# A change to a kernel

A Trainium2 kernel in Tile. Each change is traced through the code before it is run; then its result is given, and at the end why.

## The inputs

From the reference program:

~~~python
D_MODEL = 1024
BATCH = 1
SEQ = 512
DEPTH = 1
N_MEM = 256
A_HEADS = 4
A_HEAD_DIM = 64
A_V_DIM = 2 * A_HEAD_DIM
B_GROUPS = ((128, 1), (512, 4), (2048, 16))
B_HEADS_PER_GROUP = 4
B_HEAD_DIM = 128
C_HEADS = 4
C_HEAD_DIM = 128
N_BRANCHES = 3
BRANCH_WIDTH = 512
D_FF = -(-8 * D_MODEL // (3 * 256)) * 256
Q_BLOCK = 128
EPS = 1e-6
ALIBI_MAX_BIAS = 8.0
A_QK_COLS = A_HEADS * 2 * A_HEAD_DIM
A_V_COLS = A_HEADS * A_V_DIM
B_COLS = len(B_GROUPS) * B_HEADS_PER_GROUP * B_HEAD_DIM
C_Q_COLS = C_HEADS * C_HEAD_DIM
IN_SIZES = (A_QK_COLS, A_QK_COLS, A_V_COLS, B_COLS, B_COLS, B_COLS, C_Q_COLS)
D_IN = sum(IN_SIZES)
DEPTH_2 = 2
CHUNK = 64
D_MIX = D_MODEL
D_A = D_MIX // 2
D_B = D_MIX - D_A
HGRN_KDIM = 128
HGRN_HEADS = D_A // HGRN_KDIM
HGRN_VDIM = D_A // HGRN_HEADS
POOL_WINDOWS = (2, 4, 8, 16)
POOL_GROUPS = len(POOL_WINDOWS)
POOL_CH = D_B // POOL_GROUPS
D_IN_2 = 4 * D_A + D_B
D_FF_2 = ((8 * D_MODEL // 3) + 127) // 128 * 128
XA_HEADS = 4
def setup_inputs(seed=0):
    out = dict(first_inputs(seed))
    for name, value in second_inputs(seed + 1).items():
        if name != "x":
            out[name + "_2"] = value
    return out
def setup_inputs(seed=0):
    import zlib
    import numpy as np
    out = dict(_drawn_inputs(seed))
    spreads = {}
    factors = {'b_gate': 8.0,
     'a_q_norm': 4.396,
     'a_k_norm': 4.758,
     'a_lambda_k1': 8.0,
     'a_lambda_q2': 8.0,
     'a_subln': 4.902,
     'b_q_norm': 8.0,
     'b_k_norm': 8.0,
     'mem_norm': 8.0,
     'c_q_norm': 8.0,
     'c_k_norm': 8.0,
     'norm_ffn': 2.847,
     'xa_norm_2': 5.387,
     'mem_norm_2': 3.686,
     'ffn2_norm_2': 4.833}
    for name, (base, spread) in spreads.items():
        noise = np.random.default_rng([zlib.crc32(name.encode()), seed]).standard_normal(out[name].shape)
        drawn = base * np.exp(spread * noise) if base else spread * noise
        out[name] = __import__('jax').numpy.asarray(drawn.astype(out[name].dtype))
    for name, factor in factors.items():
        out[name] = (out[name] * factor).astype(out[name].dtype)
    return out
~~~

## The kernel

This version passes the check below. Parts that the changes do not touch are left out, as marked.

~~~python
from contextlib import ExitStack
import numpy as np
import concourse.bass as bass
import concourse.tile as tile
from concourse import mybir
F32 = mybir.dt.float32
F32R = mybir.dt.float32r
U32 = mybir.dt.uint32
I32 = mybir.dt.int32
U8 = mybir.dt.uint8
AF = mybir.ActivationFunctionType
ALU = mybir.AluOpType
AX = mybir.AxisListType
T, D, F, M = 512, 1024, 2816, 256
FT = F // 128
EPS = 1e-6
NEG = -1.0e30
FGROUPS = ((0, 8), (8, 8), (16, 6))
POOLW = (2, 4, 8, 16)
COLS = [
    ("norm_mix", 8), ("mem_norm", 8), ("norm_ffn", 8), ("b_gate", 24),
    ("a_q_norm", 1), ("a_k_norm", 1), ("a_subln", 1), ("b_q_norm", 1), ("b_k_norm", 1),
# ... lines 23 to 27 left out
COL = {}
NCOL = 0
# ... lines 30 to 32 left out
def wstat(w):
    k, m = w.shape
    return np.ascontiguousarray(
        w.reshape(k // 128, 128, m // 128, 128).transpose(2, 1, 0, 3)
    ).reshape(m // 128, 128, k)
def wmov(w):
    k, m = w.shape
    return np.ascontiguousarray(w.reshape(k // 128, 128, m).transpose(1, 0, 2)).reshape(128, -1)
def layout(i):
    a = {}
    perm = np.arange(T).reshape(128, 4).T.reshape(-1)
    x = i["x"][0]
    a["x"] = np.ascontiguousarray(x[perm].T).reshape(8, 128, T)
    a["mem"] = np.ascontiguousarray(i["mem"][0].T).reshape(8, 128, M)
    a["mem2"] = np.ascontiguousarray(i["mem_2"][0].T).reshape(8, 128, M)
    cols = np.zeros((128, NCOL), np.float32)
    for n, w in COLS:
        v = np.asarray(i[n], np.float32).reshape(-1)
        if v.size == 64:
            v = np.concatenate([v, v])
        cols[:, COL[n]:COL[n] + w] = v.reshape(w, 128).T
    a["cols"] = cols
    w = i["w_in"][0]
    aq, ak, av, bq, bk, bv, cq = np.split(w, np.cumsum([512, 512, 512, 1536, 1536, 1536]).tolist(), axis=1)
    units = []
    for h in range(4):
        s = slice(h * 128, h * 128 + 128)
        units.append(wmov(np.concatenate([aq[:, s], ak[:, s], av[:, s]], 1)))
    for j in range(4):
        for g in range(3):
            s = slice(g * 512 + j * 128, g * 512 + j * 128 + 128)
            units.append(wmov(np.concatenate([bq[:, s], bk[:, s], bv[:, s]], 1)))
    a["units"] = np.stack(units)
    a["wcq"] = wmov(cq)
    wm = i["w_mem_kv"][0]
    a["wck"], a["wcv"] = wmov(wm[:, :512]), wmov(wm[:, 512:])
    a["wgate"] = wstat(i["w_gate"][0])
    a["wbranch"] = np.stack([wstat(i["w_branch"][0, g]) for g in range(3)])
    a["wout"] = wstat(i["w_out"][0])
    a["w1"] = np.stack([wstat(i["w_ffn_gate"][0])] + [wstat(i[f"ffn{n}_w1_2"][l]) for l in range(2) for n in (1, 2)])
    a["w3"] = np.stack([wstat(i["w_ffn_up"][0])] + [wstat(i[f"ffn{n}_w3_2"][l]) for l in range(2) for n in (1, 2)])
    a["w2"] = np.stack([wstat(i["w_ffn_down"][0])] + [wstat(i[f"ffn{n}_w2_2"][l]) for l in range(2) for n in (1, 2)])
    wi = i["w_in_2"]
    a["wmix"] = np.stack([wstat(np.concatenate([wi[l][:, :1024], wi[l][:, 1536:]], 1)) for l in range(2)])
    a["wmixi"] = np.stack([wmov(wi[l][:, 1024:1536]) for l in range(2)])
    a["wpool"] = np.ascontiguousarray(i["pool_w_2"].transpose(0, 2, 1, 3)).reshape(2, 128, 512)
    a["wout2"] = np.stack([wstat(i["w_out_2"][l]) for l in range(2)])
    a["xwq"] = np.stack([wstat(i["xa_wq_2"][l]) for l in range(2)])
    a["xwk"] = np.stack([wstat(i["xa_wkv_2"][l][:, :1024]) for l in range(2)])
    a["xwv"] = np.stack([np.stack([wmov(i["xa_wkv_2"][l][:, 1024 + 512 * c:1536 + 512 * c]) for c in range(2)]) for l in range(2)])
    a["xwo"] = np.stack([wstat(i["xa_wo_2"][l]) for l in range(2)])
    a.update(constants())
    return a
def constants():
    s = np.arange(128)
    tok = lambda r, ss: 4 * ss + r
    delta = np.arange(-3, 4)
    dist = np.abs(4 * (s[None, None, :] - s[:, None, None]) + delta[None, :, None]).astype(np.float32)
    dist = dist.reshape(128, 896)
    ba = np.zeros((4, 128, 896), np.float32)
    for h in range(4):
        ba[h] = -(np.float32(2.0 ** (-8.0 * (h + 1) / 4)) * dist)
    bb = np.zeros((4, 128, 896 + 256), np.float32)
    ds = np.abs(s[None, :] - s[:, None])
    sl = np.exp2(-8.0 * np.arange(1, 13, dtype=np.float32) / 12).astype(np.float32)
    for j in range(4):
        bb[j][:, :896] = np.where(dist <= 64, -(sl[j] * dist), np.float32(NEG))
        d4 = (4 * ds).astype(np.float32)
        bb[j][:, 896:1024] = np.where(ds <= 64, -(sl[4 + j] * d4), np.float32(NEG))
        bb[j][:, 1024:] = np.where(ds % 4 == 0, -(sl[8 + j] * d4), np.float32(NEG))
    mk = np.zeros((128, 7, 64), np.float32)
    for n in range(7):
        h = 1 << n
        t = np.arange(128).reshape(-1, 2 * h)[:, h:].reshape(-1)
        m = (s[:, None] // (2 * h) == t[None, :] // (2 * h)) & (s[:, None] % (2 * h) < h)
        mk[:, n] = m
    ci = np.zeros((128, 64), np.float32)
    for j, w in enumerate(POOLW):
        ci[:, j * 16:(j + 1) * 16] = (np.float32(1.0) / np.minimum(np.arange(1, 17), w).astype(np.float32))[None]
    return {
        "bias_a": ba, "bias_b": bb, "masks": mk.reshape(128, 448), "cinv": ci,
        "ident": np.eye(128, dtype=np.float32),
    }
class Job:
    def __init__(self, gen):
        self.gen, self.done, self.res = gen, False, None
    def step(self):
        try:
            return next(self.gen)
        except StopIteration as e:
            self.done, self.res = True, e.value
            return 0.0
class Jobs:
    def __init__(self, tc):
        self.tc, self.queue, self.late, self.tails = tc, [], [], []
        self.due = self.since = 0.0
    def add(self, gen):
        j = Job(gen)
        self.queue.append(j)
        return j
    def defer(self, after, gen):
        j = Job(gen)
        self.late.append([after, j])
        return j
    def step(self):
        if self.late and (self.late[0][0] <= 0 or not self.queue):
            j = self.late.pop(0)[1]
            while not j.done:
                j.step()
            return 0.0
        if not self.queue:
            return None
        j = self.queue[0]
        t = j.step()
        if j.done:
            self.queue.pop(0)
        for l in self.late:
            l[0] -= t
        return t
    def pump(self, us):
        self.due += us
        while self.due > 0:
            t = self.step()
            if t is None:
                self.due = 0.0
                return
            self.due -= t
    def need(self, *jobs):
        for j in jobs:
            while not j.done:
                self.step()
    def tail(self, gen):
        j = Job(gen)
        self.tails.append(j)
        return j
    def step_tails(self):
        if self.tails:
            with self.tc.high_priority(offset=TP):
                self.tails[0].step()
            if self.tails[0].done:
                self.tails.pop(0)
    def finish(self, scale=1.0):
        while self.tails:
            self.step_tails()
            self.pump(scale)
    def weave(self, gen, scale=1.0):
        while True:
            try:
                with self.tc.high_priority(offset=HP):
                    gap = next(gen)
            except StopIteration as e:
                return e.value
            self.since += gap
            if self.since >= 1.0:
                self.since = 0.0
                self.step_tails()
            self.pump(gap * scale)
class Builder:
    def __init__(self, ctx, tc, t, out, dbg=None, plan=None):
        self.tc, self.nc, self.t, self.out, self.dbg = tc, tc.nc, t, out, dbg or {}
        p = lambda name, bufs, **k: ctx.enter_context(tc.tile_pool(name=name, bufs=bufs, **k))
        PS = bass.MemoryType.PSUM
        self.const = p("const", 1)
        self.wpool = p("wpool", 3)
        self.s4 = p("s4", S4)
        self.wk = p("wk", 2)
        self.st = p("st", 4)
        self.jobs = Jobs(tc)
        self.plan, self.used, self.fetched = plan, [], []
        self.keep = p("dram", 1, space=bass.MemoryType.DRAM).tile([2, 8, 128, 512], F32, name="keep")
        self.pmm = p("pmm", NMM, space=PS)
        self.po = p("po", NPO, space=PS)
        self.ps = p("ps", NPS, space=PS)
    def pair(self, name):
        return self.s4.tile([128, 2, 512], F32R, tag="s4", name=name)
    def f4(self, name, shape=(128, 1024)):
        return self.s4.tile(list(shape), F32, tag="s4", name=name)
    def r4(self, name, shape=(128, 1024)):
        return self.s4.tile(list(shape), F32R, tag="s4", name=name)
    def zt(self, name):
        return self.wk.tile([128, 1024], F32, tag="z", name=name, bufs=NZ)
    def ptile(self, name, shape):
        return self.wk.tile(list(shape), F32R, tag="pt", name=name, bufs=NPT)
    def f2(self, name, n=512):
        return self.wk.tile([128, 528], F32, tag="f2", name=name, bufs=NF2)[:, :n]
    def stat(self, name, n=16):
        return self.st.tile([128, n], F32, tag="stat", name=name, bufs=16)
    def astat(self, name):
        return self.st.tile([128, 16], F32, tag="astat", name=name, bufs=8)
    def bank(self, name, n=512):
        return self.pmm.tile([128, n], F32, tag="mm", name=name)
    def sbank(self, name, n=512):
        return self.ps.tile([128, n], F32, tag="ps", name=name)
    def col(self, name, i=0):
        c = COL[name] + i
        return self.cols[:, c:c + 1]
    def split(self, hi, lo, src, scale=None):
        nc = self.nc
        if scale is None:
            nc.scalar.copy(hi, src)
            nc.vector.tensor_tensor(lo, src, hi.bitcast(F32), op=ALU.subtract)
        else:
            nc.scalar.activation(hi, src, AF.Copy, scale=scale)
            nc.vector.scalar_tensor_tensor(lo, src, scale, hi.bitcast(F32), op0=ALU.mult, op1=ALU.subtract)
    def mm3(self, out, ah, al, bh, bl, start, stop):
        mm = self.nc.tensor.matmul
        mm(out, ah, bh, start=start, stop=False)
        mm(out, ah, bl, start=False, stop=False)
        mm(out, al, bh, start=False, stop=stop)
    def wload(self, name, *idx, cols=None):
        key = (name, idx, cols)
        self.used.append(key)
        if self.plan is None:
            return self.wfetch(key)
        n = len(self.used)
        assert self.plan[n - 1] == key
        while len(self.fetched) < min(n + AHEAD, len(self.plan)):
            self.fetched.append(self.wfetch(self.plan[len(self.fetched)]))
        return self.fetched[n - 1]
    def wfetch(self, key):
        name, idx, cols = key
        src = self.t[name]
        for i in idx:
            src = src[i]
        if cols:
            src = src[:, cols[0]:cols[1]]
        n = src.shape[-1]
        raw = self.wpool.tile([128, 1024], F32, tag="wraw", name="wraw", bufs=WRAW)
        hi = self.wpool.tile([128, 1024], F32R, tag="whi", name="whi", bufs=WHL)
        lo = self.wpool.tile([128, 1024], F32R, tag="wlo", name="wlo", bufs=WHL)
        self.nc.sync.dma_start(out=raw[:, :n], in_=src)
        self.split(hi[:, :n], lo[:, :n], raw[:, :n])
        return hi, lo
    def rsqrt(self, y, v, n):
        nc = self.nc
        h = self.stat("rs_h")[:, :n]
        t = self.stat("rs_t")[:, :n]
        nc.vector.tensor_scalar(h, v, -0.5, None, op0=ALU.mult)
        nc.vector.tensor_scalar(y.bitcast(U32), v.bitcast(U32), 1, None, op0=ALU.logical_shift_right)
        nc.vector.tensor_scalar(y.bitcast(I32), y.bitcast(I32), -1, 0x5F3759DF, op0=ALU.mult, op1=ALU.add)
        for _ in range(3):
            nc.vector.tensor_tensor(t, y, y, op=ALU.mult)
            nc.vector.tensor_tensor(t, t, h, op=ALU.mult)
            nc.vector.scalar_tensor_tensor(y, t, 1.5, y, op0=ALU.add, op1=ALU.mult)
    def colsum_rsqrt(self, sq, nt, ones):
        ps = self.sbank("ms")
        self.colsum(ps, 0, sq, nt, ones)
        return self.mean_rsqrt(ps, nt)[:, :nt]
    def colsum(self, ps, c, sq, nt, ones):
        for b in range(nt):
            self.nc.tensor.matmul(ps[:, c + b:c + b + 1], sq[:, b * 128:(b + 1) * 128], ones, start=True, stop=True)
    def mean_rsqrt(self, ps, n):
        v = self.stat("ms_v")[:, :n]
        self.nc.vector.tensor_scalar(v, ps[:, :n], EPS, None, op0=ALU.add)
        r = self.st.tile([128, 8], F32, tag="rt", name="rt", bufs=6)
        self.rsqrt(r[:, :n], v, n)
        return r
    def bcast(self, r, nt):
        nc = self.nc
        ps = self.sbank("bc")
        for b in range(nt):
            nc.tensor.matmul(ps[:, b * 128:(b + 1) * 128], r[:, b:b + 1].to_broadcast([128, 128]), self.ident,
                             start=True, stop=True)
        o = self.wk.tile([128, 512], F32, tag="rb", name="rb", bufs=2)
        nc.scalar.copy(o[:, :nt * 128], ps[:, :nt * 128])
        return o
    def sumsq(self, xs, n, add=None):
        nc = self.nc
        add = add or nc.gpsimd
        acc = self.f2("acc", n)
        for k in range(8):
            if k == 0:
                nc.scalar.activation(acc, xs[k], AF.Square)
            else:
                s = self.f2("sq")[:, :n]
                nc.scalar.activation(s, xs[k], AF.Square)
                add.tensor_tensor(acc, acc, s, op=ALU.add)
        return acc
    def gained(self, xs, norm, off, n=512):
        hs = []
        if n == 512:
            for k in range(8):
                h = self.pair(f"h{k}")
                self.split(h[:, 0], h[:, 1], xs[k], self.col(norm, off + k))
                hs.append((h[:, 0], h[:, 1]))
        else:
            for k in range(0, 8, 2):
                h = self.s4.tile([128, 2, 2, n], F32R, tag="s4", name=f"m{k}")
                for e in range(2):
                    self.split(h[:, e, 0], h[:, e, 1], xs[k + e], self.col(norm, off + k + e))
                    hs.append((h[:, e, 0], h[:, e, 1]))
        return hs
    def prep(self, xs, norm, off=0):
        h = self.gained(xs, norm, off)
        r = self.colsum_rsqrt(self.sumsq(xs, 512), 4, self.onesD)
        return h, r, self.bcast(r, 4)
    def gemm_fm(self, out, w, hs, order=None, base=0, start=True, stop=True):
        order = order or range(len(hs))
        wh, wl = w
        for n, k in enumerate(order):
            s = slice((base + k) * 128, (base + k + 1) * 128)
            self.mm3(out, wh[:, s], wl[:, s], hs[k][0], hs[k][1],
                     start=start and n == 0, stop=stop and n == len(order) - 1)
    def gemm_steps(self, out, w, hs, order=None, **kw):
        order = list(order or range(len(hs)))
        for n, k in enumerate(order):
            if n:
                yield out.shape[-1] * 3 / 2400
            self.gemm_fm(out, w, hs, order=[k], start=n == 0, stop=n == len(order) - 1, **kw)
    def gemm_tm(self, outs, wsrc, n, hs):
        mm = self.nc.tensor.matmul
        step = 2
        for k0 in range(0, 8, step):
            wh, wl = self.wload(*wsrc, cols=(k0 * n, (k0 + step) * n))
            for tt, o in enumerate(outs):
                for k in range(k0, k0 + step):
                    c = slice((k - k0) * n, (k - k0 + 1) * n)
                    ts = slice(tt * 128, tt * 128 + 128)
                    mm(o, hs[k][0][:, ts], wh[:, c], start=k == 0, stop=False)
                    mm(o, hs[k][0][:, ts], wl[:, c], start=False, stop=False)
                    mm(o, hs[k][1][:, ts], wh[:, c], start=False, stop=k == 7)
                yield n * step * 3 / 2400
    def load_x(self):
        xs = self.xtiles("x")
        for k in range(8):
            self.nc.sync.dma_start(out=xs[k], in_=self.t["x"][k])
        return xs
    def xtiles(self, name):
        ts = [self.f4(name, (128, 2, 512)) for _ in range(4)]
        return [ts[k // 2][:, k % 2] for k in range(8)]
    def dump(self, name, aps):
        if name in self.dbg:
            for n, ap in enumerate(aps):
                self.nc.sync.dma_start(out=self.dbg[name][n], in_=ap)
    def setup(self):
        nc, t = self.nc, self.t
        c = self.const
        self.ident = c.tile([128, 128], F32, name="ident")
        self.cols = c.tile([128, NCOL], F32, name="cols")
        nc.scalar.dma_start(out=self.cols, in_=t["cols"])
        nc.scalar.dma_start(out=self.ident, in_=t["ident"])
        self.cinv = c.tile([128, 64], F32, name="cinv")
        self.masks = c.tile([128, 576], U8, name="masks")
        self.ones = c.tile([128, 128], F32, name="ones")
        nc.vector.memset(self.ones, 1.0)
        self.onesD = c.tile([128, 1], F32, name="onesD")
        nc.vector.memset(self.onesD, 1.0 / D)
        self.ones128 = c.tile([128, 1], F32, name="ones128")
        nc.vector.memset(self.ones128, 1.0 / 128)
        self.one = self.ones[:, 0:1]
        d = c.tile([128, 48], F32, name="derived")
        self.gqa, self.gsub, self.gqb, self.gqc, self.nlam = (d[:, n:n + 1] for n in range(5))
        nc.vector.tensor_scalar(self.gqa, self.col("a_q_norm"), 64 ** -0.5, None, op0=ALU.mult)
        nc.vector.tensor_scalar(self.gsub, self.col("a_subln"), 0.8, None, op0=ALU.mult)
        nc.vector.tensor_scalar(self.gqb, self.col("b_q_norm"), 128 ** -0.5, None, op0=ALU.mult)
        nc.vector.tensor_scalar(self.gqc, self.col("c_q_norm"), 128 ** -0.5, None, op0=ALU.mult)
        self.bgh = c.tile([128, 24], F32, name="bgh")
        b = COL["b_gate"]
        nc.vector.tensor_scalar(self.bgh, self.cols[:, b:b + 24], 0.5, None, op0=ALU.mult)
        self.hnh = c.tile([128, 8], F32, name="hnh")
        b = COL["hgrn_norm_2"]
        nc.vector.tensor_scalar(self.hnh, self.cols[:, b:b + 8], 0.5, None, op0=ALU.mult)
        self.d = d
    def setup_lam(self):
        nc, d = self.nc, self.d
        l = COL["a_lambda_q1"]
        pr = d[:64, 8:10]
        nc.vector.tensor_tensor(pr[:, 0:1], self.cols[:64, l:l + 1], self.cols[:64, l + 1:l + 2], op=ALU.mult)
        nc.vector.tensor_tensor(pr[:, 1:2], self.cols[:64, l + 2:l + 3], self.cols[:64, l + 3:l + 4], op=ALU.mult)
        ps = self.sbank("lam")
        nc.tensor.matmul(ps[:, :2], self.ones[:64], pr, start=True, stop=True)
        nc.scalar.activation(d[:, 10:12], ps[:, :2], AF.Exp)
        nc.vector.tensor_scalar(self.nlam, d[:, 10:11], d[:, 11:12], 0.2, op0=ALU.subtract, op1=ALU.add)
        nc.vector.tensor_scalar(self.nlam, self.nlam, -1.0, None, op0=ALU.mult)
    def setup_lb(self):
        nc = self.nc
        nc.scalar.dma_start(out=self.cinv, in_=self.t["cinv"])
        mk = self.f2("mk", 448)
        nc.scalar.dma_start(out=mk, in_=self.t["masks"])
        nc.vector.tensor_copy(self.masks[:, :448], mk)
        nc.vector.tensor_copy(self.masks[:, 448:], self.ident)
        c = self.const.tile([128, 12, 4], F32, name="lbt")
        l = COL["lb_logits_2"]
        a0, a1 = self.cols[:, l:l + 4], self.cols[:, l + 4:l + 8]
        mx, e0, e1, s, r, lb, om, ln1, ln2, g, df, w = (c[:, n] for n in range(12))
        tt, ts, act = nc.vector.tensor_tensor, nc.vector.tensor_scalar, nc.scalar.activation
        tt(mx, a0, a1, op=ALU.max)
        tt(e0, a0, mx, op=ALU.subtract)
        tt(e1, a1, mx, op=ALU.subtract)
        act(e0, e0, AF.Exp)
        act(e1, e1, AF.Exp)
        tt(s, e0, e1, op=ALU.add)
        nc.vector.reciprocal(r, s)
        tt(e0, e0, r, op=ALU.mult)
        tt(e1, e1, r, op=ALU.mult)
        tt(lb, e0, e1, op=ALU.add)
        tt(lb, lb, e0, op=ALU.subtract)
        ts(om, lb, -1.0, 1.0, op0=ALU.mult, op1=ALU.add)
        for src, dst in ((lb, ln1), (om, ln2)):
            ts(g, src, 0.0, NEG, op0=ALU.is_le, op1=ALU.mult)
            ts(w, src, 2.0 ** -60, None, op0=ALU.max)
            act(dst, w, AF.Ln)
            tt(dst, dst, g, op=ALU.add)
        tt(df, ln2, ln1, op=ALU.subtract)
        self.om, self.lnlb, self.lnom, self.lndf = om, ln1, ln2, df
    def ffn(self, xs, idx, norm, off, rscale):
        nc = self.nc
        h, _, rb = self.prep(xs, norm, off)
        for f0, nf in FGROUPS:
            g = []
            for f in range(f0, f0 + nf):
                pg, pu = self.bank("pg"), self.bank("pu")
                self.gemm_fm(pg, self.wload("w1", idx, f), h)
                self.gemm_fm(pu, self.wload("w3", idx, f), h)
                tg, s, tu, pr = self.f2("tg"), self.f2("sg"), self.f2("tu"), self.f2("pr")
                nc.vector.tensor_tensor(tg, pg, rb, op=ALU.mult)
                nc.scalar.activation(s, tg, AF.Silu)
                nc.vector.tensor_tensor(tu, pu, rb, op=ALU.mult)
                nc.gpsimd.tensor_tensor(pr, s, tu, op=ALU.mult)
                gp = self.pair("g")
                self.split(gp[:, 0], gp[:, 1], pr)
                g.append((gp[:, 0], gp[:, 1]))
            for d in range(8):
                p = self.bank("pd")
                self.gemm_fm(p, self.wload("w2", idx, d, cols=(f0 * 128, (f0 + nf) * 128)), g)
                nc.vector.scalar_tensor_tensor(xs[d], p, rscale, xs[d], op0=ALU.mult, op1=ALU.add)
    def headnorm(self, R, nseg, w):
        nc = self.nc
        sq = self.f4("sqr")
        n = nseg * w
        nc.gpsimd.tensor_tensor(sq[:, :n], R, R, op=ALU.mult)
        v = self.stat("hn_v")[:, :nseg]
        nc.vector.tensor_reduce(v, sq[:, :n].rearrange("p (a b) -> p a b", a=nseg), axis=AX.X, op=ALU.add)
        nc.vector.tensor_scalar(v, v, 1.0 / w, EPS, op0=ALU.mult, op1=ALU.add)
        f = self.stat("hn_f")[:, :nseg]
        self.rsqrt(f, v, nseg)
        r3 = R.rearrange("p (a b) -> p a b", a=nseg)
        nc.vector.tensor_tensor(r3, r3, f[:, :, None].to_broadcast([128, nseg, w]), op=ALU.mult)
    def unit(self, u, h, r, gq, gk, seg, whole=False):
        nc = self.nc
        b = [self.bank("pu", 384) for _ in range(4)]
        yield from self.gemm_tm(b, ("units", u), 384, h)
        R = self.f4("R", (128, 4, 256))
        v = self.wk.tile([128, 512], F32, tag="vf", name="vf", bufs=NVF) if whole else self.pair("v")
# ... lines 477 to 503 left out
    def unit_res(self, job):
        self.jobs.need(job)
        late, v = job.res
        self.jobs.need(late)
        return late.res[0], late.res[1], v
# ... lines 509 to 529 left out
    def staged(self, n, *stages):
        for t in range(n + len(stages) - 1):
            for i in range(len(stages) - 1, -1, -1):
                if 0 <= t - i < n:
                    yield stages[i](t - i)
    def attn_a(self, hd, u):
# ... lines 536 to 539 left out
        po = self.po.tile([128, 512], F32, tag="po", name="po")
# ... lines 541 to 561 left out
        def turn(r):
            z = zs.pop(r)
            if r % 2 == 0:
                pts[r // 2] = self.ptile("pt", (128, 2, 4, 256))
            pt, c = pts[r // 2], slice(r % 2 * 128, r % 2 * 128 + 128)
            tr = self.sbank("tr")
            for kt in range(4):
                ks = slice(kt * 128, kt * 128 + 128)
                nc.tensor.transpose(tr[:, ks], z[:, ks], self.ident)
            self.split(pt[:, 0, :, c], pt[:, 1, :, c], tr.rearrange("p (a b) -> p a b", a=4))
            return 1.0
        def pv(r):
            if r % 2 == 0:
                return 0.0
            qs = slice((r - 1) * 128, (r + 1) * 128)
            pt = pts.pop(r // 2)
            for kt in range(4):
                ks = slice(kt * 128, kt * 128 + 128)
                self.mm3(po[:, qs], v[:, 0, ks], v[:, 1, ks], pt[:, 0, kt], pt[:, 1, kt], kt == 0, kt == 3)
            return 1.0
        yield from self.staged(4, scores, turn, pv)
        return self.jobs.tail(self.unit_rms_fm([po], "oa", [self.gsub]))
    def attn_b(self, j, us):
        nc = self.nc
# ... lines 586 to 589 left out
        po = self.po.tile([128, 512], F32, tag="po", name="po")
# ... lines 591 to 611 left out
        def turn(r):
# ... lines 613 to 616 left out
            p2 = p2s[r] = self.wk.tile([128, 256], F32, tag="pt2", name="pt2", bufs=3)
# ... lines 618 to 640 left out
        yield from self.staged(4, scores, turn, pv)
        o = self.pair("ob")
        self.split(o[:, 0], o[:, 1], po)
        return o[:, 0], o[:, 1]
    def attn_mem(self, score, pvs, sc=None):
# ... lines 646 to 669 left out
        def tail():
# ... lines 671 to 678 left out
            for vt in pvs:
                po = self.po.tile([128, 512], F32, tag="po", name="po")
                for mt in range(2):
                    self.mm3(po, vt[mt][0], vt[mt][1], pt[:, 0, mt], pt[:, 1, mt], mt == 0, mt == 1)
                o = self.pair("om")
                self.split(o[:, 0], o[:, 1], po)
                outs.append((o[:, 0], o[:, 1]))
            return outs
        return self.jobs.tail(tail())
    def load_mem(self, src):
        ms = []
        for k in range(0, 8, 4):
            m = self.f4("mem", (128, 4, 256))
            for e in range(4):
                self.nc.sync.dma_start(out=m[:, e], in_=src[k + e])
                ms.append(m[:, e])
        return ms
    def gate_pre(self, g, d, h, rb, th):
        pg = self.bank("pg")
        wg = self.wload("wgate", g * 8 + d)
        yield from self.gemm_steps(pg, wg, h)
        tg = self.f2("tg")
        self.nc.vector.tensor_tensor(tg, pg, rb, op=ALU.mult)
        self.nc.scalar.activation(th, tg, AF.Tanh, bias=self.bgh[:, g * 8 + d:g * 8 + d + 1], scale=0.5)
        yield 0.64
# ... lines 704 to 718 left out
    def block1(self):
# ... lines 720 to 727 left out
        K = self.f4("K", (128, 2, 512))
# ... lines 729 to 756 left out
        for e in range(2):
            R = self.f4("Rq", (128, 2, 512))
# ... lines 759 to 767 left out
        def attn_c(i):
# ... lines 769 to 775 left out
            def score(out, qt):
                qs = slice(qt * 128, qt * 128 + 128)
                self.mm3(out, cq[:, 0, qs], cq[:, 1, qs], kp[:, 0, ko:ko + 256], kp[:, 1, ko:ko + 256], True, True)
            vs = slice(i * 128, i * 128 + 128)
            return (yield from self.attn_mem(score, [[(v[:, 0, vs], v[:, 1, vs]) for v in cv]]))
        oc, oa, ob = [], [], []
        jc = [J.weave(attn_c(i), GC) for i in range(4)]
        acc = [self.f4("acc", (128, 2, 512)) for _ in range(4)]
# ... lines 784 to 786 left out
        for n in range(4):
# ... lines 788 to 796 left out
            gates(2, 2 * n + 1, oc, True)
            oa.append(J.weave(self.attn_a(n, u), GA))
        ubs[2] = unit_b(2)
        ths, ga, pre = [], iter(range(8)), iter(range(8))
        def th_next():
            d = next(pre)
            if d % 2 == 0:
                self.tp = self.f4("th", (128, 2, 512))
            ths.append(self.tp[:, d % 2])
            J.add(self.gate_pre(1, d, h, rb, ths[d]))
        for j in range(4):
            if j == 0:
                J.finish(GA)
                oa = [a.res[0] for a in oa]
            for _ in range((3, 2, 3, 0)[j]):
                gates(0, next(ga), oa, False)
            if j == 3:
                th_next()
# ... lines 815 to 819 left out
            else:
                for _ in range(4):
                    th_next()
            ob.append(J.weave(self.attn_b(j, us), GB))
        self.dump("oa", [a[0].bitcast(F32) for a in oa])
        self.dump("ob", [a[0].bitcast(F32) for a in ob])
        self.dump("oc", [a[0].bitcast(F32) for a in oc])
        ah = []
        for d in range(8):
            J.need(gates(1, d, ob, False, ths[d] if d < len(ths) else None))
            p = self.pair("ah")
            self.split(p[:, 0], p[:, 1], acc[d // 2][:, d % 2])
            ah.append((p[:, 0], p[:, 1]))
        xn = self.xtiles("xn")
        for d in range(8):
            xo = self.f2("xo")
            nc.sync.dma_start(out=xo, in_=t["x"][d])
            p = self.bank("po")
            self.gemm_fm(p, self.wload("wout", d), ah)
            v = lambda a: a.rearrange("p (r s) -> p r s", r=4)
            nc.vector.scalar_tensor_tensor(xn[d].rearrange("p (s r) -> p r s", r=4), v(p), 0.5, v(xo),
                                           op0=ALU.mult, op1=ALU.add)
        return xn
    def mix(self, xs, l):
# ... lines 844 to 848 left out
        Q = [self.f4("Q") for _ in range(2)]
        Z = [self.f4("Z") for _ in range(2)]
        P = [None, None]
# ... lines 852 to 856 left out
        L = [self.f4("L") for _ in range(2)]
        K = [self.f4("K") for _ in range(2)]
# ... lines 859 to 866 left out
        P = Z
        for e in range(2):
            act(K[e], K[e], AF.Exp, scale=-1.0)
        if l == 1:
# ... lines 871 to 876 left out
            for e, c, s, n in hs:
                nc.vector.tensor_scalar(P[e][:, s], P[e][:, s], self.lnom[:, n:n + 1], self.lnlb[:, n:n + 1],
                                        op0=ALU.add, op1=ALU.max)
                nc.vector.tensor_scalar(K[e][:, s], K[e][:, s], self.om[:, n:n + 1], None, op0=ALU.mult)
            for e in range(2):
                tt(P[e], P[e], L[e], op=ALU.add)
        J = self.jobs
        V, G, ob = [None] * 2, [None] * 2, [None] * 4
        def values():
            b = [self.bank("pi") for _ in range(4)]
            yield from self.gemm_tm(b, ("wmixi", l), 512, h)
            for n in range(4):
                if n % 2 == 0:
                    V[n // 2] = self.f4("V", (128, 2, 512))
                nc.scalar.mul(V[n // 2][:, n % 2], b[n], r[:, n:n + 1])
        def gate(m):
            if m % 2 == 0:
                G[m // 2] = self.f4("G")
            p = self.bank("pg")
            wg = self.wload("wmix", l, 8 + m)
            yield from self.gemm_steps(p, wg, h)
            tg, th = self.f2("tg"), self.f2("th")
            tt(tg, p, rb, op=ALU.mult)
            act(th, tg, AF.Tanh, scale=0.5)
            stt(G[m // 2][:, (m % 2) * 512:(m % 2 + 1) * 512], th, 1.0, tg, op0=ALU.add, op1=ALU.mult)
            yield 0.64
# ... lines 903 to 906 left out
        def pool(j):
# ... lines 908 to 928 left out
            def late():
                p = self.bank("pp")
                ws = slice(j * 128, j * 128 + 128)
                self.mm3(p, wp[:, 0, ws], wp[:, 1, ws], yp[:, 0], yp[:, 1], True, True)
                o = self.pair("ob")
                self.split(o[:, 0], o[:, 1], p, self.col("pool_scale_2", l * 4 + j))
                ob[j] = (o[:, 0], o[:, 1])
                yield 0.7
            return J.defer(8.0, late())
# ... lines 938 to 946 left out
        jkv = J.add(self.mem_kv(l, jm))
        oa = []
        for e in range(2):
            oa.append(J.weave(self.hgrn(e, Q[e], K[e], P[e], V, G, l, jv, jg), GH))
        return oa, ob, jkv
    def mix_out(self, oa, ob, l):
        nc, J = self.nc, self.jobs
        pre = []
        def begin():
            for d in range(NPRE):
                p, w = self.bank("pd"), self.wload("wout2", l, d)
                pre.append((p, w))
                for c in range(0, 4, 2):
                    self.gemm_fm(p, w, [None] * 4 + ob, order=(4 + c, 5 + c), start=c == 0, stop=False)
                    yield 1.3
        J.add(begin())
        J.finish(GF)
        J.need(*J.queue)
        o = [a for j in oa for a in j.res] + ob
        xs = self.xtiles("x")
        for d in range(8):
# ... lines 968 to 979 left out
    def hgrn(self, e, q, k, P, V, Gs, l, jv, jg):
        nc = self.nc
        act, tt = nc.scalar.activation, nc.vector.tensor_tensor
        S = self.f4("S")
        nc.gpsimd.memset(S, 0.0)
        AT = self.zt("AT").rearrange("p (a b) -> p a b", a=8)
# ... lines 986 to 998 left out
        def halves(a, hs):
            v = a.rearrange("p (g c) -> p g c", c=2 * hs)
            return v[:, :, :hs], v[:, :, hs:]
        X = self.f4("X1", (128, 1, 512)), self.f4("X2", (128, 2, 512))
        for n in range(9):
# ... lines 1004 to 1017 left out
            if n < 8:
                G_ = 1024 // (2 * hs)
                nc.gpsimd.tensor_tensor(Sl, Sl, Pr[:, :, hs - 1:hs].to_broadcast([128, G_, hs]), op=ALU.add)
                tt(Pr, Pr, Pl[:, :, hs - 1:hs].to_broadcast([128, G_, hs]), op=ALU.add)
            ps = self.sbank("lv")
            if n < 7:
                for b in range(8):
                    c = slice(b * 64, b * 64 + 64)
                    mm(ps[:, c], ks[:, b * 128:b * 128 + 128], eq[:, c])
                    yield 1 / 8
                at = AT.rearrange("p a (g c) -> p a g c", c=2 * hs)[:, :, :, hs:]
                mk = self.masks[:, None, n * 64:(n + 1) * 64].to_broadcast([128, 8, 64])
                nc.vector.copy_predicated(at, mk.rearrange("p a (g c) -> p a g c", c=hs),
                                          ps.rearrange("p (a g c) -> p a g c", a=8, c=hs))
            elif n == 7:
                for b in range(4):
                    s = slice(b * 128, b * 128 + 128)
                    mm(ps[:, s], ek[:, s], eq[:, s])
                    yield 1 / 4
                nc.scalar.copy(X[0][:, 0], ps)
            else:
                for c in range(2):
                    if c:
                        ps = self.sbank("lv")
                    for b in range(2):
                        s, ts = slice(c * 256 + b * 128, c * 256 + b * 128 + 128), slice(c * 256, c * 256 + 256)
                        mm(ps[:, b * 256:(b + 1) * 256], ek[:, s], eq[:, ts])
                        yield 1 / 4
                    nc.scalar.copy(X[1][:, c], ps)
        def tail():
            self.jobs.need(jv)
            pos = [self.po.tile([128, 512], F32, tag="po", name="po"), self.sbank("po1")]
            for c, po in enumerate(pos):
                vs = slice((2 * e + c) * 128, (2 * e + c + 1) * 128)
                for b in range(4):
                    bs = slice(b * 128, b * 128 + 128)
                    x1 = slice((2 * c + b // 2) * 128, (2 * c + b // 2 + 1) * 128)
                    src = [(b, AT[:, 4 * c + b])]
                    if b % 2:
                        src.append((b - 1, X[0][:, 0, x1]))
                    if b >= 2:
                        for n in range(2):
                            src.append((n, X[1][:, c, n * 256 + (b - 2) * 128:n * 256 + (b - 1) * 128]))
                    for n, (sb, a) in enumerate(src):
                        nc.tensor.matmul(po[:, bs], V[sb // 2][:, sb % 2, vs], a, start=n == 0, stop=n == len(src) - 1)
            n = l * 4 + 2 * e
            self.jobs.need(*jg[2 * e:2 * e + 2])
            return (yield from self.unit_rms_fm(pos, "oh", [self.hnh[:, n + c:n + c + 1] for c in range(2)],
                                                [Gs[e][:, c * 512:(c + 1) * 512] for c in range(2)]))
        return self.jobs.tail(tail())
    def mem_stats(self):
        nc = self.nc
        mem = self.load_mem(self.t["mem2"])
        r = self.colsum_rsqrt(self.sumsq(mem, M), 2, self.onesD)
        self.rm2 = self.const.tile([128, 2], F32, name="rm2")
        nc.vector.tensor_copy(self.rm2, r[:, :2])
        self.rmb2 = self.const.tile([128, 256], F32, name="rmb2")
        nc.vector.tensor_copy(self.rmb2, self.bcast(r, 2)[:, :256])
    def mem_prep(self, l):
        mem = self.load_mem(self.t["mem2"])
        yield 0.0
        return self.gained(mem, "mem_norm_2", l * 8, M)
    def mem_kv(self, l, jm):
        nc, t = self.nc, self.t
        mg = jm.res
        ks = []
        for m in range(8):
            if m % 2 == 0:
                kp = self.pair("xk")
            p = self.bank("pk", 256)
            wk = self.wload("xwk", l, m)
            yield from self.gemm_steps(p, wk, mg)
            tk = self.f2("tk", 256)
            nc.vector.tensor_tensor(tk, p, self.rmb2, op=ALU.mult)
            c = slice((m % 2) * 256, (m % 2) * 256 + 256)
            self.split(kp[:, 0, c], kp[:, 1, c], tk)
            ks.append((kp[:, 0, c], kp[:, 1, c]))
            yield 0.32
        vs = [[None, None], [None, None]]
        for c in range(2):
            b = [self.bank("pv") for _ in range(2)]
            yield from self.gemm_tm(b, ("xwv", l, c), 512, mg)
            for mt in range(2):
                v = self.pair("xv")
                self.split(v[:, 0], v[:, 1], b[mt], self.rm2[:, mt:mt + 1])
                vs[mt][c] = v
        return ks, vs
    def xattn(self, xs, kv, l):
        nc, t = self.nc, self.t
        ks, vs = kv
        h = self.gained(xs, "xa_norm_2", l * 8)
        r = self.colsum_rsqrt(self.sumsq(xs, 512), 4, self.onesD)
        sc = self.st.tile([128, 4], F32, tag="sc", name="sc", bufs=2)
        nc.vector.tensor_scalar(sc, r, 1.0 / 16, None, op0=ALU.mult)
        J = self.jobs
        def query(m):
            p = self.bank("pq")
            wq = self.wload("xwq", l, m)
            yield from self.gemm_steps(p, wq, h)
            q = self.pair("xq")
            self.split(q[:, 0], q[:, 1], p)
            yield 0.64
            return q
        jq = [J.add(query(m)) for m in range(8)]
        J.pump(15.0)
        os = []
        for i in range(4):
            J.need(*jq[2 * i:2 * i + 2])
            qs = [j.res for j in jq[2 * i:2 * i + 2]]
            def score(out, qt, qs=qs, i=i):
                s = slice(qt * 128, qt * 128 + 128)
                for c in range(2):
                    self.mm3(out, qs[c][:, 0, s], qs[c][:, 1, s], ks[2 * i + c][0], ks[2 * i + c][1], c == 0, c == 1)
            pvs = []
            for c in range(2):
                o = slice((i % 2) * 256 + c * 128, (i % 2) * 256 + c * 128 + 128)
                pvs.append([(vs[mt][i // 2][:, 0, o], vs[mt][i // 2][:, 1, o]) for mt in range(2)])
            os.append(J.weave(self.attn_mem(score, pvs, sc), GX))
        J.finish()
        os = [o for j in os for o in j.res]
        for d in range(8):
            p = self.bank("pd")
            self.gemm_fm(p, self.wload("xwo", l, d), os)
            nc.vector.tensor_tensor(xs[d], p, xs[d], op=ALU.add)
    def final(self, xs):
        nc = self.nc
        r = self.colsum_rsqrt(self.sumsq(xs, 512), 4, self.onesD)
        rb = self.bcast(r, 4)
        for k in range(8):
            y = self.f2("y")
            nc.vector.scalar_tensor_tensor(y, xs[k], self.col("final_norm_2", k), rb, op0=ALU.mult, op1=ALU.mult)
            nc.sync.dma_start(out=self.out[k], in_=y)
    def run(self, phases="all"):
        self.setup()
        if phases in ("all", "b1"):
            xs = self.block1()
        else:
            xs = self.load_x()
        self.setup_lb()
        self.mem_stats()
        self.dump("x1", xs)
        if phases == "b1":
            return self.final(xs)
        self.ffn(xs, 0, "norm_ffn", 0, 1.0)
        self.dump("x2", xs)
        if phases == "ffn":
            return self.final(xs)
        for l in range(2):
            self.ffn(xs, 1 + 2 * l, "ffn1_norm_2", l * 8, 0.5)
            self.dump(f"f1_{l}", xs)
            oa, ob, jkv = self.mix(xs, l)
            xs = self.mix_out(oa, ob, l)
            self.dump(f"mix_{l}", xs)
            self.xattn(xs, jkv.res, l)
            self.dump(f"xa_{l}", xs)
            self.ffn(xs, 2 + 2 * l, "ffn2_norm_2", l * 8, 0.5)
            self.dump(f"f2_{l}", xs)
        self.final(xs)
S4 = 27
NVF = 4
NZ = 3
NPT = 2
NF2 = 7
WRAW = 3
WHL = 3
AHEAD = 3
NMM, NPS, NPO = 4, 3, 1
TL = True
JM = 7
HP, TP = 0, 0
NPRE, GF = 3, 2.0
H0, H1 = 1.0, 1.0
GA, GB, GC, GH, GX = 3, 3.5, 1.5, 5, 2.5
class Planned(Exception):
    pass
def build(nc, arrays, phases="all", dbg=()):
    import concourse.bacc as bacc
    def trace(nc, plan):
        t = {}
        for n, a in arrays.items():
            t[n] = nc.dram_tensor(f"in_{n}_dram", a.shape, mybir.dt.from_np(a.dtype), kind="ExternalInput").ap()
        out = nc.dram_tensor("out_0_dram", (8, 128, T), F32, kind="ExternalOutput").ap()
        dt = {n: nc.dram_tensor(f"dbg_{n}", (k, 128, T), F32, kind="ExternalOutput").ap() for n, k in dbg}
        with tile.TileContext(nc, schedule_with_timeline_sim=TL) as tc, ExitStack() as ctx:
            b = Builder(ctx, tc, t, out, dt, plan)
            b.run(phases)
            if plan is None:
                raise Planned(b.used)
    try:
        trace(bacc.Bacc("TRN2", target_bir_lowering=False, num_devices=1), None)
    except Planned as e:
        plan = e.args[0]
    trace(nc, plan)
def kernel(**inputs):
    import concourse.bacc as bacc
    from concourse.bass_utils import run_bass_kernel_spmd
    arrays = layout({k: np.asarray(v) for k, v in inputs.items()})
    nc = bacc.Bacc("TRN2", target_bir_lowering=False, num_devices=1)
    build(nc, arrays)
    res = run_bass_kernel_spmd(nc, [{f"in_{n}_dram": a for n, a in arrays.items()}], core_ids=[0])
    o = res.results[0]["out_0_dram"]
    return np.ascontiguousarray(o.reshape(D, T).T).reshape(1, T, D)
~~~

## The check

Each version is built for the chip and then run in the instruction-level simulator with its race detector on. The run must end, and the outputs must be finite and agree with the reference within bounds. A version can fail by a data race, a semaphore race, a deadlock, NaN or inf, wrong values, a read of memory that it has not written, or a refusal by the build. The simulator fills memory that was never written with NaN and refuses most reads of bytes that still belong to an earlier tile. Tile gives a tile its slot at its first write; tiles of one tag take their slots in the order in which the code first writes them, while other ready work may be reordered; a deadlock over slots is found when the kernel is built.

## Change 1, to the kernel above

~~~diff
--- before.py
+++ after.py
@@ -194,7 +194,7 @@
         PS = bass.MemoryType.PSUM
         self.const = p("const", 1)
         self.wpool = p("wpool", 3)
-        self.s4 = p("s4", S4)
+        self.s4 = p("s4", 1)
         self.wk = p("wk", 2)
         self.st = p("st", 4)
         self.jobs = Jobs(tc)
@@ -204,11 +204,12 @@
         self.po = p("po", NPO, space=PS)
         self.ps = p("ps", NPS, space=PS)
     def pair(self, name):
-        return self.s4.tile([128, 2, 512], F32R, tag="s4", name=name)
+        return self.slot(name, (128, 2, 512), F32R)
+    def slot(self, name, shape, dtype):
+        tag = TAGS.get(name, "s4")
+        return self.s4.tile(list(shape), dtype, tag=tag, name=name, bufs=SLOTS[tag])
     def f4(self, name, shape=(128, 1024)):
-        return self.s4.tile(list(shape), F32, tag="s4", name=name)
-    def r4(self, name, shape=(128, 1024)):
-        return self.s4.tile(list(shape), F32R, tag="s4", name=name)
+        return self.slot(name, shape, F32)
     def zt(self, name):
         return self.wk.tile([128, 1024], F32, tag="z", name=name, bufs=NZ)
     def ptile(self, name, shape):
@@ -317,7 +318,7 @@
                 hs.append((h[:, 0], h[:, 1]))
         else:
             for k in range(0, 8, 2):
-                h = self.s4.tile([128, 2, 2, n], F32R, tag="s4", name=f"m{k}")
+                h = self.slot(f"m{k}", (128, 2, 2, n), F32R)
                 for e in range(2):
                     self.split(h[:, e, 0], h[:, e, 1], xs[k + e], self.col(norm, off + k + e))
                     hs.append((h[:, e, 0], h[:, e, 1]))
@@ -1173,10 +1174,12 @@
             self.ffn(xs, 2 + 2 * l, "ffn2_norm_2", l * 8, 0.5)
             self.dump(f"f2_{l}", xs)
         self.final(xs)
-S4 = 27
-NVF = 4
+S4, SO, SR = 20, 5, 3
+SLOTS = {"s4": S4, "o": SO, "r": SR}
+TAGS = dict.fromkeys(("oa", "ob", "om", "oh", "g", "ah"), "o") | dict.fromkeys(("R", "sqr"), "r")
+NVF = 3
 NZ = 3
-NPT = 2
+NPT = 1
 NF2 = 7
 WRAW = 3
 WHL = 3
~~~

### Trace

1. The hunks in order.
 - `self.s4 = p("s4", S4)` becomes `p("s4", 1)`. The pool default drops to 1 and each tile now gives its own `bufs`.
 - `pair`, `f4` and the new `slot` choose a tag by name: `TAGS.get(name, "s4")` with `bufs=SLOTS[tag]`. `r4` is removed.
 - In `gained`, the `m{k}` tiles go through `slot`, with the same shape and dtype.
 - Constants: `S4` 27 to 20, new `SO` = 5 and `SR` = 3, `NVF` 4 to 3, `NPT` 2 to 1. `TAGS` sends oa, ob, om, oh, g and ah to tag "o", and R and sqr to tag "r".
 - No semaphore, PSUM tag or index is edited.

2. Space. Every tile here is 1024 four-byte elements per partition, so 4 KiB. Before: 27 × 4 = 108 KiB. After: (20 + 5 + 3) × 4 = 112 KiB, which is 4 KiB more. The `pt` tag holds `(128, 2, 4, 256)`, 2048 elements or 8 KiB, and loses one slot. The `vf` tag holds 512 elements, 2 KiB, and loses one slot. The net is 4 − 8 − 2 = −6 KiB, so the total shrinks and no space refusal arises.

3. Names and definitions. `SLOTS` and `TAGS` are module globals read only when `slot` runs, after the module has loaded. All three tags that `TAGS.get` can return ("s4", "o", "r") are keys of `SLOTS`. Names such as "Rq", "K", "acc" and "h0" fall to "s4". Could a caller still use `r4`? No printed line calls it; the left-out lines cannot be judged. Dtypes are unchanged: `pair` still passes F32R and `f4` F32, so operand legality is unaffected by `slot`.

4. `NPT` = 1 in `attn_a`. Does the single `pt` slot form a cycle? `staged(4, scores, turn, pv)` runs stages from last to first for each t.
 - t=1: `turn(0)` makes pts[0], then `scores(1)`.
 - t=2: `pv(0)` returns 0.0, `turn(1)` fills the second half of pts[0], then `scores(2)`.
 - t=3: `pv(1)` pops pts[0] and issues its matmuls, then `turn(2)` makes pts[1].
 - t=5, the last: `pv(3)` reads pts[1].
The last reader of pts[0] is therefore written before the first write of pts[1]. `if 0 <= t - i < n: yield stages[i](t - i)` under the descending loop closes it. The `pt` allocation in `attn_mem` is in left-out lines and stays open.

5. `NVF` = 3. `v` in `unit` uses `vf` only with `whole`. `attn_b` takes `us`, with three groups per j by the layout. How early the next j's units are fetched stands in left-out lines of `block1`, so nothing is concluded.

6. Tag "r", 3 slots. In `headnorm`, `sqr` is written from R and read by the `tensor_reduce` directly after, so it is short-lived. R is held by its unit into the left-out part of `unit`. One unit needs two slots of the three; how many units overlap is not printed. No finding.

7. Tag "o" in `ffn`. How many "g" tiles live at once? The first group is `(0, 8)`. For f = 0 to 7 the code does `gp = self.pair("g")`, splits into it and appends to `g`. Only afterwards does `for d in range(8)` run `gemm_fm(p, ..., g)`, which reads every entry of `g` for every d.
 - f=0 to f=4 take slots 1 to 5 of tag "o", even if every slot is free at entry.
 - f=5 needs a sixth slot. The earliest release is that of g[0], after its last reader, the matmul of d=7.
 - The d=7 product comes after d=0, whose chain over k = 0 to 7 reads g[5], g[6] and g[7].
The sixth tile waits for a release that waits for the sixth tile to be written.

8. Could reordering break that cycle? Suppose the d=7 matmuls on g[0] ran before g[5] is written. The release of g[0] needs its readers in all eight d chains. Each chain takes a `bank("pd")` from `mm`, which has `NMM` = 4 slots. A bank is freed only after `scalar_tensor_tensor(xs[d], p, ...)` reads the finished product, which needs all eight g tiles. At most four of the eight chains can be open, so g[0] to g[4] all keep unserved readers. The Trainium skill also says that matmuls start and complete in program order. The cycle holds on any schedule.

9. Is it met earlier, in `block1`? There `for d in range(8)` does `p = self.pair("ah")` and appends eight tiles to `ah`. Then each of eight `wout` products runs `gemm_fm(p, self.wload("wout", d), ah)` over all eight. Tag "o" has five slots, so ah[5] waits for ah[0], whose last reader is in the d=7 product. The output bank is again `mm` with four slots, so the argument of step 8 carries over. The writer `self.split(p[:, 0], p[:, 1], acc[d // 2][:, d % 2])` is printed, as is the reader.

10. Before that in `block1`, oc has four "om" tiles and oa four "oa" tiles. At n=3, `gates(2, 2 * n + 1, oc, True)` still reads oc, while the tails of earlier `attn_a` calls already want oa tiles: 4 + 1 fills tag "o", and oa[1] must wait for the last oc gate. Whether that alone closes a cycle depends on left-out lines; `ah` does not.

11. Further "o" users. In `xattn`, four heads each give two "om" tiles, so `os` has eight entries, all read by each `xwo` product. `mix_out` joins two pairs of "oh" tiles, one pair from each `hgrn` call, with four "ob" tiles, again eight. Both exceed five, later in the run.

12. Could a read of stale bytes come first? A new tile of a tag takes a slot only at its first write and only after release, so the shortage appears as waiting, not as overwritten data. Steps 2 and 3 leave no printed reason for a refusal over space or operands. The certain fault met first is `ah` in `block1`, with "g" of `ffn` next. The forecast is a cycle over the slots of tag "o", found when the kernel is built.

Verdict before the run: it deadlocks (chance of passing: 2 in 100).

### Result

The version deadlocked.

~~~text
DeadlockException: Deadlock detected!
Tile ah_6181 (needed by I-6182, InstTensorCopy from kernel.py::233) is waiting for a slot of tag 'o' of pool 's4' (bufs=5); all of that tag's slots are held by ah_6056, ah_6081, ah_6106, ah_6131, ah_6156.
Tile whi_6312 (needed by I-6315, InstTensorCopy from kernel.py::233) is waiting for a slot of tag 'whi' (without tag= or offset=, a tile's tag is its name) of pool 'wpool' (bufs=3); all of that tag's slots are held by whi_6221, whi_6247, whi_6281.
Tile wraw_6413 (needed by I-6416, InstDMACopy from kernel.py::264) is waiting for a slot of tag 'wraw' (without tag= or offset=, a tile's tag is its name) of pool 'wpool' (bufs=3); all of that tag's slots are held by wraw_6311, wraw_6345, wraw_6379.
Tile xo_6546 (needed by I-6547, InstDMACopy from kernel.py::837) is waiting for a slot of tag 'f2' of pool 'wk' (bufs=7); all of that tag's slots are held by xo_6308, xo_6342, xo_6376, xo_6410, xo_6444, xo_6478, xo_6512.
If the tiles on a line above must be live at the same time, raise bufs= for their tag or give some of them another tag.
  line 1219, in kernel: build(nc, arrays)
  line 1213, in build: trace(nc, plan)
  line 1204, in trace: with tile.TileContext(nc, schedule_with_timeline_sim=TL) as tc, ExitStack() as ctx:
~~~

## Trying a fix

Step 9 found it: ah_6181 is the sixth "ah" tile, and five earlier ones hold tag 'o'; whi, wraw and xo queue behind. Steps 7 and 11 name further eights. `xattn` adds one: 20 tiles (xs, kv, h) fill "s4" before `xq`.

~~~diff
--- before.py
+++ after.py
@@ -682,5 +682,5 @@
                 for mt in range(2):
                     self.mm3(po, vt[mt][0], vt[mt][1], pt[:, 0, mt], pt[:, 1, mt], mt == 0, mt == 1)
-                o = self.pair("om")
+                o = self.pair("om" if sc is None or self.jobs.queue else "om3")
                 self.split(o[:, 0], o[:, 1], po)
                 outs.append((o[:, 0], o[:, 1]))
@@ -1064,5 +1064,5 @@
             n = l * 4 + 2 * e
             self.jobs.need(*jg[2 * e:2 * e + 2])
-            return (yield from self.unit_rms_fm(pos, "oh", [self.hnh[:, n + c:n + c + 1] for c in range(2)],
+            return (yield from self.unit_rms_fm(pos, ("oh", "oh1")[e], [self.hnh[:, n + c:n + c + 1] for c in range(2)],
                                                 [Gs[e][:, c * 512:(c + 1) * 512] for c in range(2)]))
         return self.jobs.tail(tail())
@@ -1175,7 +1175,7 @@
             self.dump(f"f2_{l}", xs)
         self.final(xs)
-S4, SO, SR = 20, 5, 3
+S4, SO, SR = 20, 6, 3
 SLOTS = {"s4": S4, "o": SO, "r": SR}
-TAGS = dict.fromkeys(("oa", "ob", "om", "oh", "g", "ah"), "o") | dict.fromkeys(("R", "sqr"), "r")
+TAGS = dict.fromkeys(("oa", "ob", "om", "oh"), "o") | dict.fromkeys(("R", "sqr", "S", "X1", "X2", "oh1", "xq"), "r")
 NVF = 3
 NZ = 3
~~~

In "s4", `ffn` needs 4 + 8 + 8 = 20 tiles, and `ah` likely at most 18. Tag "o" holds four `ob` and two `oh`; once the queue of queries is empty, `om` goes to "s4". "r" serves `S`, `X1`, `X2`, then `oh1`, then `xq`. The 29 slots take 116 KiB, 2 KiB less in all than the passing kernel. The main risk is `mix`: its pool and memory tiles, partly left out, may exceed 20 "s4" slots, a fault hidden until now. Chance of passing: 50 in 100.

The patched version passed the check.

The run confirms that the `ah` cycle is gone and that no slot shortage remains for the check; the patched version was not run on a chip. The patch cures the fault and keeps the split, but gives up "o" for `ah` and `g` and leaves `ffn` no spare "s4" slot. Moving `S`, `X1` and `X2` was meant to ease a pressure in `mix` guessed from left-out lines; no hunk was tested alone.

## Why change 1 failed

Tiles that must live together need that many slots of their tag. The rule comes from the message and the code: each `wout` product reads all of `ah`, the eight products share four `mm` banks, and no bank is freed before its product is complete, so no reordering releases a slot.

Before the change, these lines were safe because every name shared the 27 slots of "s4".

On a chip. The build stops while the instructions are being ordered, so no program exists and nothing reaches a chip.

The trace in hindsight. Step 9 decided it, with the right tag, tile and order. One false phrase in step 2: "Every tile here is 1024 four-byte elements". `X1` is `(128, 1, 512)`, 512 elements; the slot stays 4 KiB and the net −6 KiB holds.

Steps 5 and 6, and the `attn_mem` part of step 4, stopped at left-out lines; step 10 leaned on them too. The result settles step 10's doubt: the build got past the oc and oa tiles, since ah tiles hold all five slots.

The later faults of steps 7 and 11 were not reached in the failing version. The patched version lacks them: "g" falls to "s4", the later "om" tiles of `xattn` go there too, and the second pair of "oh" tiles goes to "r". The trace counted only tag "o" in `xattn`. It missed that four `xs` tiles, eight of `kv` and eight of `h` fill the 20 slots of "s4" before the first `xq`; no run showed that shortage.

To carry over. When a shared tile tag is split by name, count for each new tag, and for what is left of the old one, the tiles that must be live at the same time, such as the eight `ah` entries that every `wout` product reads, and compare that with its `bufs`.
